# A change to a kernel

A Trainium2 kernel in Tile. Each change is traced through the code before it is run; then its result is given, and at the end why.

## The inputs

From the reference program:

~~~python
D_MODEL = 1024
BATCH = 1
SEQ = 512
DEPTH = 1
SSM_GROUP_CH = 16
SSM_WIDTH = D_MODEL // 2
SSM_GROUPS = SSM_WIDTH // SSM_GROUP_CH
SSM_STATE = 64
DT_MIN = 1e-3
DT_MAX = 1e-1
GMLP_WIDTH = D_MODEL // 2
GMLP_HEADS = 8
GMLP_HEAD_DIM = GMLP_WIDTH // GMLP_HEADS
CHUNK = 128
PROJ_WIDTH = SSM_WIDTH + 2 * GMLP_WIDTH + 2 * D_MODEL
N_EXPERTS = 32
TOP_K = 4
D_EXPERT = D_MODEL
SWIGLU_LIMIT = 7.0
SWIGLU_ALPHA = 1.702
ROUTE_BLOCK = 128
N_MOD = 6
EPS = 1e-6
kernel_name = 'hybrid_s5_gmlp_moe_block'
_first_inputs = setup_inputs
_narrow_inputs = setup_inputs
~~~

The reference program's inputs, by name, type and shape:

~~~text
x: float32 [1, 512, 1024]
c: float32 [1, 1024]
ada_w: float32 [1, 1024, 6144]
ada_b: float32 [1, 6144]
norm1_g: float32 [1, 1024]
w_in: float32 [1, 1024, 3584]
ssm_a_re: float32 [1, 32, 64]
ssm_a_im: float32 [1, 32, 64]
ssm_log_dt: float32 [1, 32]
ssm_b_re: float32 [1, 32, 64, 16]
ssm_b_im: float32 [1, 32, 64, 16]
ssm_c_re: float32 [1, 32, 16, 64]
ssm_c_im: float32 [1, 32, 16, 64]
ssm_d: float32 [1, 512]
ssm_glu_w: float32 [1, 512, 512]
ssm_glu_b: float32 [1, 512]
w_branch_a: float32 [1, 512, 1024]
gmlp_ln_g: float32 [1, 512]
gmlp_ln_b: float32 [1, 512]
gmlp_ws: float32 [1, 8, 128, 128]
gmlp_bs: float32 [1, 8, 128]
w_branch_b: float32 [1, 512, 1024]
w_out: float32 [1, 1024, 1024]
norm2_g: float32 [1, 1024]
router_w: float32 [1, 1024, 32]
router_b: float32 [1, 32]
moe_w_in: float32 [1, 32, 1024, 2048]
moe_b_in: float32 [1, 32, 2048]
moe_w_out: float32 [1, 32, 1024, 1024]
moe_b_out: float32 [1, 32, 1024]
final_g: float32 [1024]
~~~

## The kernel

This version passes the check below. Parts that the changes do not touch are left out, as marked.

~~~python
import math
from contextlib import ExitStack, nullcontext
import concourse.bass as bass
import concourse.tile as tile
from concourse import mybir
from concourse.bass import ds
from concourse._compat import with_exitstack
F32 = mybir.dt.float32
F32R = mybir.dt.float32r
BF16 = mybir.dt.bfloat16
I32 = mybir.dt.int32
U32 = mybir.dt.uint32
AF = mybir.ActivationFunctionType
OP = mybir.AluOpType
MAGIC = 12582912.0
TWO_PI_A = 6.28125
TWO_PI_B = 0.0019350051879882812
TWO_PI_C = 2.0 * math.pi - TWO_PI_A - TWO_PI_B
INV_TWO_PI = 1.0 / (2.0 * math.pi)
LN2_A = 0.693359375
LN2_B = math.log(2.0) - LN2_A
EPS = 1e-6
RSQRT_MAGIC = 1597463007.0
S, D = 512, 1024
NE, TOPK, DE = 32, 4, 1024
SLOT = 32
NBMAX = S // SLOT
LIMIT, ALPHA = 7.0, 1.702
def dap(src, offset, dims):
    return bass.AP(tensor=src.tensor, offset=src.offset + offset, ap=dims)
@with_exitstack
def tile_hybrid_block(ctx: ExitStack, tc: tile.TileContext, x, c, ada_w, ada_b, norm1_g, w_in,
# ... lines 33 to 37 left out
    v, sc, pe, gp = nc.vector, nc.scalar, nc.tensor, nc.gpsimd
    PS = bass.MemoryType.PSUM
    const = ctx.enter_context(tc.tile_pool(name="const", bufs=1))
    big = ctx.enter_context(tc.tile_pool(name="big", bufs=nh))
    dram = ctx.enter_context(tc.tile_pool(name="dram", bufs=1, space=bass.MemoryType.DRAM))
    front = ExitStack()
    sm = front.enter_context(tc.tile_pool(name="sm", bufs=1))
    sst = ExitStack()
    ssm = sst.enter_context(tc.tile_pool(name="ssm", bufs=1, side="right"))
    wst = ExitStack()
    wsp = wst.enter_context(tc.tile_pool(name="wsp", bufs=3))
    psg = front.enter_context(tc.tile_pool(name="psg", bufs=4, space=PS))
    psm = front.enter_context(tc.tile_pool(name="psm", bufs=4, space=PS))
    def H(shape, dt=F32, name="h"):
        return big.tile(shape, dt, tag="H", name=name)
    def G():
        return psg.tile([128, 512], F32, tag="g", name="g")
    def M():
        return psm.tile([128, 512], F32, tag="m", name="m")
    def dump(name, ap):
        if dbg is not None and name in dbg:
            gp.dma_start(dbg[name], ap)
    jp = sm.tile([128, 128], I32, name="jp")
    gp.iota(jp, pattern=[[1, 128]], base=0, channel_multiplier=-1)
    ident = const.tile([128, 128], F32, name="ident")
    v.tensor_scalar(ident, jp, 0.0, None, op0=OP.is_equal)
    halfpi = const.tile([128, 1], F32, name="halfpi")
    v.memset(halfpi, math.pi / 2)
    iota_c = sm.tile([128, 128], F32, name="iota_c")
    gp.iota(iota_c, pattern=[[1, 128]], base=0, channel_multiplier=0,
            allow_small_or_imprecise_dtypes=True)
    cR = sm.tile([8, 128], F32, name="cR")
    nc.sync.dma_start(cR, dap(c, 0, [[128, 8], [1, 128]]))
    def quarter_rows(src, offset, eng):
        t = wsp.tile([128, 256], F32, tag="rb", bufs=3, name="rb")
        for q in range(4):
            eng.dma_start(t[32 * q:32 * q + 32, :], dap(src, offset + 256 * q, [[0, 32], [1, 256]]))
        return t
    r_b1 = quarter_rows(ada_b, 1024, nc.scalar)
    r_b0 = quarter_rows(ada_b, 0, nc.scalar)
    r_g1 = quarter_rows(norm1_g, 0, nc.scalar)
    def ada_load(vec):
        t = []
        for kk in range(4):
            w = H([128, 2, 1024], name="adaw")
            nc.sync.dma_start(w, dap(ada_w, 2 * kk * 128 * 6144 + vec * 1024,
                                     [[6144, 128], [128 * 6144, 2], [1, 1024]]))
            t.append(w)
        return t
    xt = []
    for i in range(2):
# ... lines 89 to 102 left out
    def wload(src, width, k0, nk, col):
        w = H([128, nk, 512], name="wraw")
        nc.sync.dma_start(w, dap(src, k0 * 128 * width + col,
                                 [[width, 128], [128 * width, nk], [1, 512]]))
        return w
    def wloads(src, width, K, col):
        return [wload(src, width, k0, 4, col) for k0 in range(0, K, 4)]
    raw_in = [wloads(w_in, 3584, 8, 512 * g) for g in range(3)]
    rt = ssm.tile([128, 128], F32, name="rt")
    v.memset(rt, 0.0)
    sml = ssm.tile([128, 34], F32, name="sml")
# ... lines 114 to 123 left out
    def rsqrt_of(dst, ms, pool, n):
        t = pool.tile([128, n], F32, tag="rs_t", bufs=2, name="rs_t")
        u = pool.tile([128, n], F32, tag="rs_u", bufs=2, name="rs_u")
        v.tensor_scalar(t, ms, EPS, None, op0=OP.add)
        v.tensor_scalar(dst.bitcast(I32), t.bitcast(I32), -0.5, RSQRT_MAGIC, op0=OP.mult, op1=OP.add)
        for _ in range(3):
            v.tensor_mul(u, dst, dst)
            v.tensor_mul(u, u, t)
            v.tensor_scalar(u, u, -0.5, 1.5, op0=OP.mult, op1=OP.add)
            v.tensor_mul(dst, dst, u)
    ssq8, ssq = sm.tile([128, 2, 4], F32, name="ssq8"), sm.tile([128, 4], F32, name="ssq")
# ... lines 135 to 139 left out
    rstd1 = sm.tile([128, 4], F32, name="rstd1")
# ... lines 141 to 144 left out
    def split(dst_hi, dst_lo, src, lo=v):
        sc.activation(dst_hi, src, AF.Copy)
        lo.tensor_sub(dst_lo, src, dst_hi)
    def tt(shape, name):
        return ssm.tile([128] + list(shape), F32, name=name)
# ... lines 150 to 153 left out
    are, aim = cols[:, 0:16], cols[:, 16:32]
    keep = sm.tile([128, 12], F32, name="keep")
# ... lines 156 to 161 left out
    v.tensor_scalar(kk_, kk_, MAGIC, None, op0=OP.subtract)
    v.tensor_scalar(kk_, kk_, -1000.0, 1000.0, op0=OP.max, op1=OP.min)
    v.scalar_tensor_tensor(ff_, kk_, -LN2_A, ldt, op0=OP.mult, op1=OP.add)
    v.scalar_tensor_tensor(ff_, kk_, -LN2_B, ff_, op0=OP.mult, op1=OP.add)
    v.tensor_scalar(ff_, ff_, -1.0, 1.0, op0=OP.max, op1=OP.min)
    pw = tt([16], "pw")
    v.tensor_scalar(pw, ff_, 1.0 / 5040.0, None, op0=OP.mult)
    for n in (720.0, 120.0, 24.0, 6.0, 2.0, 1.0):
        v.scalar_tensor_tensor(pw, pw, 1.0 / n, ff_, op0=OP.add, op1=OP.mult)
    v.tensor_scalar(kk_, kk_, -127.0, 127.0, op0=OP.max, op1=OP.min)
    v.tensor_scalar(kk_, kk_, 127.0, 8388608.0, op0=OP.add, op1=OP.mult)
    ki = ssm.tile([128, 16], I32, name="ki")
# ... lines 174 to 179 left out
    def reduce_angle(dst, src, kt):
        v.tensor_scalar(kt, src, INV_TWO_PI, MAGIC, op0=OP.mult, op1=OP.add)
        v.tensor_scalar(kt, kt, MAGIC, None, op0=OP.subtract)
        v.scalar_tensor_tensor(dst, kt, -TWO_PI_A, src, op0=OP.mult, op1=OP.add)
        v.scalar_tensor_tensor(dst, kt, -TWO_PI_B, dst, op0=OP.mult, op1=OP.add)
        v.scalar_tensor_tensor(dst, kt, -TWO_PI_C, dst, op0=OP.mult, op1=OP.add)
        v.tensor_scalar(dst, dst, -math.pi, math.pi, op0=OP.max, op1=OP.min)
    r1 = tt([16], "r1")
    reduce_angle(r1, th, t1)
    em, ta = tt([16], "em"), tt([16], "ta")
    v.tensor_scalar(ta, aa, -100.0, 100.0, op0=OP.max, op1=OP.min)
    v.tensor_scalar(ta, ta, 1.0 / 64.0, None, op0=OP.mult)
    v.tensor_scalar(em, ta, 1.0 / math.factorial(13), None, op0=OP.mult)
# ... lines 193 to 203 left out
    LB = tt([2, 4, 16], "LB")
    LC = tt([2, 4, 16], "LC")
# ... lines 206 to 209 left out
    def cmul(dr, di, ar, ai, br, bi, p, q):
        v.tensor_mul(p, ar, br)
        v.tensor_mul(q, ai, bi)
        v.tensor_sub(dr, p, q)
        v.tensor_mul(p, ar, bi)
        v.tensor_mul(q, ai, br)
        v.tensor_add(di, p, q)
# ... lines 217 to 239 left out
    CB = tt([2, 4, 16], "CB")
# ... lines 241 to 256 left out
    cT = sm.tile([128, 8], F32, name="cT")
    sc.activation(cT, cps[:, 0:8], AF.Silu)
    cTr = sm.tile([128, 8, 32], F32, name="cTr")
    v.tensor_copy(cTr, cT.unsqueeze(2).to_broadcast([128, 8, 32]))
    def ada_vec(vec, w):
        ps = M()
        for k in range(8):
            for q in range(4):
                pe.matmul(ps[32 * q:32 * q + 32, 0:256], cTr[:, k, :],
                          w[k // 2][:, k % 2, 256 * q:256 * q + 256], start=(k == 0), stop=(k == 7))
        return ps
    def to_cols(row, name):
        ps = M()
        for j in range(2):
            pe.transpose(ps[:, 128 * j:128 * j + 128], row[:, 128 * j:128 * j + 128], ident)
        col = sm.tile([128, 8], F32, name=name)
        v.tensor_copy(col.rearrange("p (q j) -> p q j", j=2),
                      ps[:, 0:256].rearrange("p (j q r) -> p q j r", j=2, q=4)[:, :, :, 0])
        return col
    with tc.high_priority():
        rv = wsp.tile([128, 512], F32, tag="t2", bufs=2, name="rv")[:, 0:256]
        ps = ada_vec(1, ada1)
        v.scalar_tensor_tensor(rv, ps[:, 0:256], 1.0, r_b1, op0=OP.add, op1=OP.add)
        rv1 = wsp.tile([128, 512], F32, tag="t2", bufs=2, name="rv")[:, 0:256]
        v.tensor_mul(rv1, rv, r_g1)
        a1 = to_cols(rv1, "a1")
        rv = wsp.tile([128, 512], F32, tag="t2", bufs=2, name="rv")[:, 0:256]
# ... lines 284 to 288 left out
        for k in range(8):
# ... lines 290 to 293 left out
            h32 = wsp.tile([128, 512], F32, tag="t2", bufs=2, name="h32")
# ... lines 295 to 299 left out
    def product(src, width, col, acts, channel_major, evac, staggered=False, raws=None, lo=v):
        K = len(acts)
# ... lines 302 to 304 left out
        def step(kp, m):
            whi, wlo = ws[kp]
            ms = slice(128 * m, 128 * m + 128)
            for kk in range(2):
                k = 2 * kp + kk
# ... lines 310 to 317 left out
        for kp in range(K // 2):
            raw = raws[kp // 2][:, 2 * (kp % 2):2 * (kp % 2) + 2, :]
            whi = wsp.tile([128, 2, 512], F32R, tag="whi", name="whi")
            wlo = wsp.tile([128, 2, 512], F32R, tag="wlo", name="wlo")
# ... lines 322 to 331 left out
    us = dram.tile([512, 4, 128], F32, name="us")
    zs = dram.tile([512, 4, 128], F32, name="zs")
    def evac_u(m, ps):
        t = wsp.tile([128, 4, 128], F32, tag="t2", bufs=2, name="uT")
        sc.activation(t, ps.rearrange("p (c t) -> p t c", t=4), AF.Copy)
        gp.dma_start(us[128 * m:128 * m + 128], t)
# ... lines 338 to 346 left out
    def expand(dre, dim, coef, xre, xim, tmp, k0, neg):
        def cc(i):
            return coef[:, i, :, k0:k0 + 4].rearrange("p t k -> p k t").unsqueeze(3).to_broadcast([128, 4, 4, 16])
        def xx(a_):
            return a_[:, k0:k0 + 4].unsqueeze(2).to_broadcast([128, 4, 4, 16])
        re, im, p, q = [tmp[:, n].rearrange("p (k t h) -> p k t h", k=4, t=4) for n in range(4)]
        v.tensor_mul(p, cc(0), xx(xre))
# ... lines 354 to 367 left out
    kps = psm.tile([128, 512], F32, tag="m", name="kps")
    BT = [H([128, 16, 128], name="BT") for _ in range(2)]
# ... lines 370 to 383 left out
    pidx = ssm.tile([128, 4], F32, name="pidx")
    pi = sm.tile([128, 2], I32, name="pi")
# ... lines 386 to 397 left out
    IM = H([128, 16, 4, 32], name="IM")
# ... lines 399 to 401 left out
    CC = [H([128, 16, 128], name="CC") for _ in range(2)]
    for qd in range(4):
        ex = H([128, 2, 4, 256], name="ex")
        qs = slice(4 * qd, 4 * qd + 4)
        expand(CC[0][:, qs], CC[1][:, qs], LC, csel[:, 0], csel[:, 1], ex[:, 1], 4 * qd, True)
    ct, st = H([128, 16, 128], name="ct"), H([128, 16, 128], name="st")
# ... lines 408 to 410 left out
    for pr in range(16):
        v.scalar_tensor_tensor(st[:, pr], iota_c, phh[:, pr:pr + 1], ct[:, pr], op0=OP.mult, op1=OP.subtract)
        v.scalar_tensor_tensor(st[:, pr], iota_c, phl[:, pr:pr + 1], st[:, pr], op0=OP.mult, op1=OP.add)
    v.tensor_scalar(st, st, -0.5, 0.5, op0=OP.max, op1=OP.min)
    sc.activation(ct, st, AF.Abs)
    sc.activation(ct, ct, AF.Sin, scale=-6.2831845, bias=halfpi)
# ... lines 417 to 426 left out
    U = H([128, 16, 128], name="U")
# ... lines 428 to 431 left out
    for qd in range(4):
# ... lines 433 to 447 left out
        for a in range(2):
            for j in range(4):
                js = slice(128 * j, 128 * j + 128)
                v.tensor_tensor_scan(wk[:, 2 + a, js], e4[:, k0 + j:k0 + j + 1].to_broadcast([128, 128]),
                                     wk[:, a, js], 0.0, op0=OP.mult, op1=OP.add)
        ss = wsp.tile([128, 2, 4, 129], F32, tag="ss", bufs=1, name="ss")
        v.memset(ss[:, :, :, 0:1], 0.0)
# ... lines 455 to 479 left out
    if upto < 2:
        wst.close()
        sst.close()
        front.close()
        return
    sig = {}
    def gate(g, half, lo):
        sig[g, half] = t = H([128, 4, 512], name="sig")
        product(w_in, 3584, 1536 + 1024 * g + 512 * half, hT, True,
                lambda m, ps, t=t: sc.activation(t[:, m], ps, AF.Sigmoid), lo=lo)
    rows4 = dram.tile([4, 1024], F32, name="rows4")
    def ada_row(vec, r):
        rb_ = quarter_rows(ada_b, 1024 * vec, gp)
        ps = ada_vec(vec, ada_load(vec))
        rv = wsp.tile([128, 512], F32, tag="t2", bufs=2, name="rv")[:, 0:256]
        if vec == 4:
            g2_ = quarter_rows(norm2_g, 0, gp)
            v.scalar_tensor_tensor(rv, ps[:, 0:256], 1.0, rb_, op0=OP.add, op1=OP.add)
            v.tensor_mul(rv, rv, g2_)
        else:
            v.tensor_add(rv, ps[:, 0:256], rb_)
        gp.dma_start(dap(rows4, 1024 * r, [[256, 4], [1, 256]]), rv[0:128:32, :])
# ... lines 502 to 516 left out
    bst, mv = sm.tile([128, 4, 6], F32, name="bst"), sm.tile([128, 4, 2], F32, name="mv")
# ... lines 518 to 520 left out
    rstdv = sm.tile([128, 4], F32, name="rstdv")
# ... lines 522 to 526 left out
    for hh in range(4):
        ps = M()
        for j in range(2):
            hd = 2 * hh + j
            hs = slice(64 * hd, 64 * hd + 64)
            o = ps[:, 256 * j:256 * j + 256].rearrange("p (n c) -> p n c", n=4)
            pe.matmul(o, wsr[:, 1, hd], gv[:, :, hs], start=True, stop=True)
# ... lines 534 to 547 left out
    mc = ctx.enter_context(tc.tile_pool(name="mc", bufs=1, side="right", reuse_waits="tile"))
# ... lines 549 to 559 left out
    qsel = mc.tile([128, 3, 128], F32, bufs=1, name="qsel")
    esel = mc.tile([128, 16], F32, bufs=1, name="esel")
# ... lines 562 to 584 left out
    def evac_glu(m, ps):
        t = wsp.tile([128, 512], F32, tag="t2", bufs=2, name="gs")
        sc.activation(t, ps, AF.Sigmoid, bias=glu_bc[:, m:m + 1])
        v.tensor_mul(zt[:, m], t, zt[:, m])
        split(ahi[:, m], alo[:, m], zt[:, m])
# ... lines 590 to 593 left out
    mlo = [H([128, 4, 512], F32R, name="mlo") for _ in range(2)]
    aT = [(ahi[:, k], alo[:, k]) for k in range(4)]
    for half in range(2):
        def evac_a(m, ps, half=half):
            t = sig[0, half][:, m]
            tv = t.rearrange("p (c t) -> p c t", t=4)
            v.tensor_mul(tv, ps.rearrange("p (t c) -> p c t", t=4), tv)
            mm = wsp.tile([128, 512], F32, tag="t2", bufs=2, name="mm")
            v.tensor_add(mm, t, sig[1, half][:, m])
            split(mhi[half][:, m], mlo[half][:, m], mm)
            if half == 0 and m == 0:
                dump("m0", mm)
        product(w_branch_a, 1024, 512 * half, aT, True, evac_a, raws=raw_a[half])
    mT = [(mhi[k // 4][:, k % 4], mlo[k // 4][:, k % 4]) for k in range(8)]
    W = {}
    def weight_loads():
        for e in range(n_exp):
            W[e] = ([], [])
            for k in range(8):
                t = H([128, 2, 1024], name="wi")
                nc.sync.dma_start(t, dap(moe_w_in, (e * 1024 + 128 * k) * 2048, [[2048, 128], [1, 2048]]))
                W[e][0].append(t)
# ... lines 616 to 623 left out
    def prefetch(upto_):
        while loaded[0] < upto_ and next(loads, 1) is None:
            loaded[0] += 1
# ... lines 627 to 635 left out
    gate2q = mc.tile([128, 256], F32, bufs=1, name="gate2q")
    gate2h = mc.tile([128, 512], F32, bufs=1, name="gate2h")
    for q in range(4):
        nc.scalar.dma_start(gate2q[32 * q:32 * q + 32], dap(rows4, 3072 + 256 * q, [[0, 32], [1, 256]]))
    for q in range(2):
        nc.scalar.dma_start(gate2h[64 * q:64 * q + 64], dap(rows4, 3072 + 512 * q, [[0, 64], [1, 512]]))
    acc = dram.tile([S + 64, 1024], F32, name="acc")
    hrow = dram.tile([S, 1024], F32, name="hrow")
    acc4, acc2 = acc.rearrange("t (q d) -> (t q) d", q=4), acc.rearrange("t (q d) -> (t q) d", q=2)
    hrow4, hrow2 = hrow.rearrange("t (q d) -> (t q) d", q=4), hrow.rearrange("t (q d) -> (t q) d", q=2)
    misc = H([128, 2048], name="misc")
    zrow, mk16 = misc[:, 0:512], misc[:, 1024:1536].rearrange("p (a e) -> p a e", e=32)
    prod16 = misc[:, 1536:2048].rearrange("p (a e) -> p a e", e=32)
    gp.memset(zrow, 0.0)
    gp.dma_start(dap(acc, S * 1024, [[512, 128], [1, 512]]), zrow)
    rw = misc[:, 512:768].rearrange("p (k e) -> p k e", k=8)
    gp.dma_start(rw, dap(router_w, 0, [[32, 128], [128 * 32, 8], [1, 32]]))
    rb = misc[:, 768:800]
    gp.dma_start(rb, dap(router_b, 0, [[0, 128], [1, 32]]))
    tri = sm.tile([128, 128], BF16, name="tri")
    v.tensor_scalar(tri, jp, 0.0, None, op0=OP.is_gt)
    ones = sm.tile([128, 128], BF16, name="ones")
    v.memset(ones, 1.0)
    pidf = sm.tile([128, 3], F32, name="pidf")
    pii = sm.tile([128, 2], I32, name="pii")
    v.tensor_scalar(pii[:, 0:1], pi[:, 0:1], 5, None, op0=OP.arith_shift_right)
    v.tensor_scalar(pii[:, 1:2], pi[:, 0:1], 6, None, op0=OP.arith_shift_right)
    v.tensor_copy(pidf[:, 0:1], pi[:, 0:1])
    v.tensor_copy(pidf[:, 1:3], pii)
    ptok, pq, pj2 = [pidf[:, n:n + 1] for n in range(3)]
    offs = mc.tile([128, 4], F32, name="offs")
    v.tensor_scalar(offs[:, 0:1], pq, -4.0, None, op0=OP.add)
    v.tensor_sub(offs[:, 1:2], ptok, pq)
    v.tensor_scalar(offs[:, 1:2], offs[:, 1:2], float(4 * S + 4), None, op0=OP.add)
    v.tensor_scalar(offs[:, 2:3], pj2, -2.0, None, op0=OP.add)
    v.tensor_sub(offs[:, 3:4], ptok, pj2)
    v.tensor_scalar(offs[:, 3:4], offs[:, 3:4], float(2 * S + 2), None, op0=OP.add)
    iota_r = misc[:, 800:928]
    rvt = H([128, 2048], F32R, name="rvt")
    rv = rvt[:, 0:1536].rearrange("p (a n e) -> p a n e", n=3, e=32)
    rep64 = sm.tile([128, 128], F32R, name="rep64")
    rep32 = [rvt[:, 1536 + 128 * j:1664 + 128 * j] for j in range(4)]
    gp.iota(iota_r, pattern=[[0, 2], [1, 64]], base=0, channel_multiplier=0,
            allow_small_or_imprecise_dtypes=True)
    v.tensor_scalar(rep64, iota_r, ptok, None, op0=OP.is_equal)
    gp.iota(iota_r, pattern=[[0, 4], [1, 32]], base=0, channel_multiplier=0,
            allow_small_or_imprecise_dtypes=True)
    for j in range(4):
        v.tensor_scalar(rep32[j], iota_r, 32.0 * j, ptok, op0=OP.add, op1=OP.is_equal)
    tok4 = sm.tile([128, 4, 4], F32, name="tok4")
    for i in range(4):
        v.tensor_scalar(tok4[:, i], ptok.to_broadcast([128, 4]), float(128 * i + 1), None, op0=OP.add)
    oh = H([128, 16, 128], F32R, name="oh")
    h2s = [H([128, 2, 1024], name="h2") for _ in range(2)]
    h2t = H([128, 2, 1024], name="h2t")
    ssq2, rstd2 = sm.tile([128, 2, 4], F32, name="ssq2"), sm.tile([128, 4], F32, name="rstd2")
    lg = sm.tile([128, 4, 32], F32, name="lg")
    m8, i8 = sm.tile([128, 4, 8], F32, name="m8"), sm.tile([128, 4, 8], U32, name="i8")
    def squares(i, j):
        sc.activation(misc[:, 1024 + 512 * (i % 2):1536 + 512 * (i % 2)], x2[i // 2][:, i % 2, 512 * j:512 * j + 512],
                      AF.Square, scale=1.0 / 32.0, accum_out=ssq2[:, j, i:i + 1])
    def evac_o(half):
        def f(m, ps):
            hs = slice(512 * half, 512 * half + 512)
            t = wsp.tile([128, 512], F32, tag="t2", bufs=2, name="og")
            v.tensor_mul(t, ps, gate1[:, hs])
            xx = x2[m // 2][:, m % 2, hs]
            v.tensor_add(xx, t, xx)
            if half:
                token_tile(m)
            else:
                squares(m, 0)
        return f
    def token_tile(i):
        prefetch(pf[i])
        xx = x2[i // 2][:, i % 2]
        gp.dma_start(acc[128 * i:128 * i + 128], xx)
        squares(i, 1)
        t, u = [sm.tile([128, 1], F32, tag=n, bufs=2, name=n) for n in ("rs1", "rs2")]
        y = rstd2[:, i:i + 1]
        v.tensor_scalar(t, ssq2[:, 0, i:i + 1], ssq2[:, 1, i:i + 1], EPS, op0=OP.add, op1=OP.add)
        v.tensor_scalar(y.bitcast(I32), t.bitcast(I32), -0.5, RSQRT_MAGIC, op0=OP.mult, op1=OP.add)
        v.tensor_scalar(t, t, -0.5, None, op0=OP.mult)
        for _ in range(3):
            v.tensor_scalar(u, y, y, t, op0=OP.mult, op1=OP.mult)
            v.scalar_tensor_tensor(y, u, 1.5, y, op0=OP.add, op1=OP.mult)
        h2, hT_ = h2s[i // 2][:, i % 2], h2t[:, i % 2]
        for j in range(2):
            js = slice(512 * j, 512 * j + 512)
            v.scalar_tensor_tensor(h2[:, js], xx[:, js], y, g2row[:, js], op0=OP.mult, op1=OP.mult)
            (gp if i < 3 else v).tensor_add(h2[:, js], h2[:, js], sh2row[:, js])
            ps = M()
            for k in range(4):
                pe.transpose(ps[:, 128 * k:128 * k + 128], h2[:, 512 * j + 128 * k:512 * j + 128 * k + 128], ident)
            sc.activation(hT_[:, js], ps, AF.Copy)
        gp.dma_start(hrow[128 * i:128 * i + 128], h2)
        lps = M()
        for k in range(8):
            pe.matmul(lps[:, 0:32], hT_[:, 128 * k:128 * k + 128], rw[:, k], start=(k == 0), stop=(k == 7))
        v.tensor_add(lg[:, i], lps[:, 0:32], rb)
        v.max(m8[:, i], lg[:, i])
        v.max_index(i8[:, i], m8[:, i], lg[:, i])
    product(w_out, 1024, 0, mT, False, evac_o(0), raws=raw_o)
    product(w_out, 1024, 512, mT, False, evac_o(1), staggered=True)
    dump("x2", x2[0][:, 0])
    wst.close()
    idf = sm.tile([128, 16], F32, name="idf")
    v.tensor_copy(idf.rearrange("p (i k) -> p i k", k=4), i8[:, :, 0:4])
    i32 = iota_c[:, 0:32].unsqueeze(1).to_broadcast([128, 16, 32])
    v.tensor_tensor(mk16, idf.unsqueeze(2).to_broadcast([128, 16, 32]), i32, op=OP.is_equal)
    msk = sm.tile([128, 4, 32], BF16, name="msk")
    with nc.allow_low_precision("sums of four zeros or ones"):
        v.reduce_sum(msk, mk16.rearrange("p (i k) e -> p i e k", k=4), axis=mybir.AxisListType.X)
    pps, cps = M(), M()
    for i in range(4):
        o = pps[:, 32 * i:32 * i + 32]
        pe.matmul(o, tri, msk[:, i], start=True, stop=(i == 0))
        for j in range(i):
            pe.matmul(o, ones, msk[:, j], start=False, stop=(j == i - 1))
    for j in range(4):
        pe.matmul(cps[:, 0:32], ones, msk[:, j], start=(j == 0), stop=(j == 3))
    v.tensor_mul(prod16.rearrange("p (i k) e -> p i k e", k=4), mk16.rearrange("p (i k) e -> p i k e", k=4),
                 pps[:, 0:128].rearrange("p (i e) -> p i e", e=32).unsqueeze(2).to_broadcast([128, 4, 4, 32]))
    pos = mc.tile([128, 16], F32, name="pos")
    v.reduce_sum(pos, prod16, axis=mybir.AxisListType.X)
    ex_, wsum = sm.tile([128, 4, 4], F32, name="ex_"), sm.tile([128, 4], F32, name="wsum")
    v.tensor_sub(ex_, m8[:, :, 0:4], m8[:, :, 0:1].to_broadcast([128, 4, 4]))
    sc.activation(ex_, ex_, AF.Exp)
    v.reduce_sum(wsum, ex_, axis=mybir.AxisListType.X)
    v.reciprocal(wsum, wsum)
    v.tensor_mul(ex_, ex_, wsum.unsqueeze(2).to_broadcast([128, 4, 4]))
    whl = sm.tile([128, 2, 16], F32R, name="whl")
    exf = ex_.rearrange("p i k -> p (i k)")
    v.tensor_copy(whl[:, 0], exf)
    v.tensor_sub(whl[:, 1], exf, whl[:, 0].bitcast(F32))
    for n, val in enumerate((tok4.rearrange("p i k -> p (i k)"), whl[:, 0].bitcast(F32), whl[:, 1].bitcast(F32))):
        v.tensor_mul(rv[:, :, n], mk16, val.unsqueeze(2).to_broadcast([128, 16, 32]))
    rt = ctx.enter_context(tc.tile_pool(name="rt", bufs=1, side="right", reuse_waits="tile"))
    tab0 = rt.tile([128, 32, 3, 3], I32, name="tab0")
    tabl = rt.tile([128, 32, NBMAX - 4, 3], I32, name="tabl")
    nbt = rt.tile([1, 32], I32, name="nbt")
    nbf = sm.tile([1, 32], F32, name="nbf")
    v.tensor_scalar(nbf, cps[0:1, 0:32], 1.0 / SLOT, (SLOT - 1) / (2.0 * SLOT), op0=OP.mult, op1=OP.add)
    v.tensor_scalar(nbf, nbf, MAGIC, MAGIC, op0=OP.add, op1=OP.subtract)
    v.tensor_copy(nbt, nbf)
    def slots(ch, io, ps_, pool):
        t = ps_()
        for n in range(16):
            v.tensor_scalar(oh[:, n], io, float(128 * ch), pos[:, n:n + 1], op0=OP.add, op1=OP.is_equal)
            pe.matmul(t[:, 0:96], oh[:, n], rv[:, n].rearrange("p a e -> p (a e)"), start=(n == 0), stop=(n == 15))
        r = pool.tile([128, 96], F32R, tag="slt", bufs=1, name="slt")
        sc.activation(r, t[:, 0:96], AF.Copy)
        return r
    def tables(r, reps, tab, halves, ps_, pool):
        N = len(reps)
        ps = ps_()
        for n, rep in enumerate(reps):
            pe.matmul(ps[:, 96 * n:96 * n + 96], rep, r, start=True, stop=True)
        pv = ps[:, 0:96 * N].rearrange("p (n v e) -> p n v e", n=N, v=3)
        iv, em = [pool.tile([128, 4, 32], F32, tag=n, bufs=1, name=n)[:, 0:N] for n in ("iv", "em")]
        tv = tab.rearrange("p e n w -> p n e w")
        parts = ([(slice(0, 1), 2.0, 2)] if halves else []) + [(slice(int(halves), N), 4.0, 0)]
        v.tensor_scalar(em, pv[:, :, 0], 0.0, None, op0=OP.is_equal)
        for sl, mul, o in parts:
            v.tensor_scalar(iv[:, sl], pv[:, sl, 0], mul, offs[:, o:o + 1], op0=OP.mult, op1=OP.add)
        v.scalar_tensor_tensor(tv[:, :, :, 0], em, 8192.0, iv, op0=OP.mult, op1=OP.add)
        for sl, mul, o in parts:
            v.scalar_tensor_tensor(tv[:, sl, :, 1], em[:, sl], offs[:, o + 1:o + 2], iv[:, sl], op0=OP.mult, op1=OP.add)
        v.reduce_sum(tv[:, :, :, 2].bitcast(F32), pv[:, :, 1:3].rearrange("p n v e -> p n e v"),
                     axis=mybir.AxisListType.X)
    xab = [rt.tile([128, 512], F32, name=f"xab{a}") for a in range(2)]
    xcd = [[rt.tile([128, 256], F32, name=f"xcd{a}{b}") for b in range(2)] for a in range(2)]
    xlo = rt.tile([128, 256], F32, name="xlo")
    for t in xab + xcd[0] + xcd[1] + [xlo]:
        gp.memset(t, 0.0)
    iota_l = misc[:, 1536:1664]
    v.tensor_copy(iota_l, iota_c)
    tables(slots(0, iota_c, M, sm), [rep64, rep32[2], rep32[3]], tab0, True, M, sm)
    if upto < 3:
        front.close()
        return
    front.close()
    mo = ctx.enter_context(tc.tile_pool(name="mo", bufs=2, reuse_waits="tile"))
    pab = ctx.enter_context(tc.tile_pool(name="pab", bufs=1, space=PS, reuse_waits="tile"))
    pcd = ctx.enter_context(tc.tile_pool(name="pcd", bufs=2, space=PS, reuse_waits="tile"))
    pst = ctx.enter_context(tc.tile_pool(name="pst", bufs=2, space=PS, reuse_waits="tile"))
    def PT():
        return pst.tile([128, 512], F32, tag="pt", name="pt")
    def gather(dst, rows_, idx, n):
        gp.indirect_dma_start(out=dst, out_offset=None, in_=rows_,
                              in_offset=bass.IndirectOffsetOnAxis(ap=idx, axis=0),
                              bounds_check=n * S - 1, oob_is_err=False)
    def gather_all(e):
        gather(xab[e % 2], hrow2, tab0[:, e, 0, 0:1], 2)
        for b in range(2):
            gather(xcd[e % 2][b], hrow4, tab0[:, e, 1 + b, 0:1], 4)
    def transposed(src, n, tag, bufs):
        ps = PT()
        for j in range(n):
            pe.transpose(ps[:, 128 * j:128 * j + 128], src[:, 128 * j:128 * j + 128], ident)
        t = mo.tile([128, n, 128], F32, tag=tag, bufs=bufs, name=tag)
        sc.activation(t.rearrange("p a b -> p (a b)"), ps[:, 0:128 * n], AF.Copy)
        return t
    def swiglu(g, u, act, sg):
        v.tensor_scalar(g, g, LIMIT, None, op0=OP.min)
        sc.activation(sg, g, AF.Sigmoid, scale=ALPHA)
        v.tensor_scalar(u, u, -LIMIT, LIMIT, op0=OP.max, op1=OP.min)
        v.tensor_mul(sg, g, sg)
        v.scalar_tensor_tensor(act, u, 1.0, sg, op0=OP.add, op1=OP.mult)
    def biased(o, s_, n, cols_, first=True):
        return pe.matmul(o, s_, bhl[:, n, cols_], start=first, stop=False)
    def ab_up(xT, wi, sel, n):
        p = pab.tile([128, 2, 512], F32, tag="pu", name="pu")
        for u in range(2):
            m = biased(p[:, u], sel[:, 1 + u], n, slice(0, 512))
            if u == 0:
                tc.keep_in_program_order(m)
        for k, u in [(k, u) for k in range(4) for u in range(2)] + [(k, u) for u in range(2) for k in range(4, 8)]:
            for g in range(2):
                pe.matmul(p[64 * g:64 * g + 64, u, :].rearrange("p (a b) -> p a b", a=2),
                          xT[:, k % 4, 64 * (k // 4):64 * (k // 4) + 64],
                          wi[k][:, :, 512 * g + 256 * u:512 * g + 256 * u + 256], start=False, stop=(k == 7))
        return p
    def ab_down(aT, wo, sel, n):
        p = pab.tile([128, 512], F32, tag="pd", name="pd")
        for u in range(2):
            biased(p[:, 256 * u:256 * u + 256], sel[:, 1 + u], n, slice(512, 768), u == 0)
        for i, k in enumerate((0, 1, 4, 5, 2, 3, 6, 7)):
            g_, j_ = divmod(k, 4)
            for g in range(2):
                pe.matmul(p[64 * g:64 * g + 64, :], aT[j_ // 2][:, j_ % 2, 64 * g_:64 * g_ + 64],
                          wo[k // 2][:, k % 2, 512 * g:512 * g + 512], start=False, stop=(i == 7))
        return p
    def PC():
        return pcd.tile([128, 512], F32, tag="pc", name="pc")
    def c_up(x_, act, wi, sel, n):
        xT, p = transposed(x_, 2, "xc", 2), PC()
        biased(p, sel[:, 0], n, slice(0, 512))
        for k in range(8):
            for g in range(4):
                pe.matmul(p[32 * g:32 * g + 32, :].rearrange("p (a b) -> p a b", a=2),
                          xT[:, k % 2, 32 * (k // 2):32 * (k // 2) + 32], wi[k][:, :, 256 * g:256 * g + 256],
                          start=False, stop=(k == 7))
        sg = mo.tile([128, 256], F32, tag="sg", bufs=2, name="sg")
        swiglu(p[:, 0:256], p[:, 256:512], act, sg)
    def c_down(act, wo, sel, n, row):
        aT, p = transposed(act, 2, "ac", 2), PC()
        biased(p[:, 0:256], sel[:, 0], n, slice(512, 768))
        for k in range(8):
            for g in range(4):
                pe.matmul(p[32 * g:32 * g + 32, 0:256], aT[:, k % 2, 32 * (k // 2):32 * (k // 2) + 32],
                          wo[k // 2][:, k % 2, 256 * g:256 * g + 256], start=False, stop=(k == 7))
        y = mo.tile([128, 256], F32, tag="yc", bufs=2, name="yc")
        v.scalar_tensor_tensor(y, p[:, 0:256], row[:, 2:3].bitcast(F32), gate2q, op0=OP.mult, op1=OP.mult)
        give(y, acc4, row[:, 1:2])
    def give(y, rows_, icol):
        gp.indirect_dma_start(out=rows_, out_offset=bass.IndirectOffsetOnAxis(ap=icol, axis=0),
                              in_=y, in_offset=None, compute_op=OP.add)
    def late_cols(e, ib):
        t = mo.tile([128, 3], I32, tag="lc", bufs=1, name="lc")
        v.tensor_copy(t, tabl[:, e, ds(ib - 4, 1), :].rearrange("p o w -> p (o w)"))
        return t
    late = dram.tile([NBMAX, 128, 256], F32, name="late")
    def of(ib):
        return late[ds(ib, 1)].rearrange("o p d -> (o p) d")
    gather_all(0)
    for ch in range(1, 4):
        tables(slots(ch, iota_l, PT, mo), rep32, tabl[:, :, 4 * ch - 4:4 * ch], False, PT, mo)
    if dbg is not None:
        dump("nbf", nbf)
        for n_, t_, w_ in (("tab0", tab0, 288), ("tabl", tabl, 1152)):
            if n_ in dbg:
                td = h2s[0].rearrange("p a b -> p (a b)")[:, 0:w_]
                tr_ = t_.rearrange("p e n w -> p (e n) w")
                for w2 in range(3):
                    v.tensor_copy(td.rearrange("p (m w) -> p m w", w=3)[:, :, w2],
                                  tr_[:, :, w2].bitcast(F32) if w2 == 2 else tr_[:, :, w2])
                dump(n_, td)
        if "hrow" in dbg:
            gp.dma_start(h2s[1][:, 0], hrow[0:128])
            dump("hrow", h2s[1][:, 0])
    prefetch(24)
    for e in range(n_exp):
        wi, wo = W[e]
        if e + 1 < n_exp:
            gather_all(e + 1)
        n = e // 16
        nb = nc.values_load(nbt[0:1, e:e + 1], min_val=0, max_val=NBMAX)
        sel = mo.tile([128, 3, 128], F32R, tag="sel", bufs=2, name="sel")
        v.tensor_scalar(sel, qsel, esel[:, e % 16:e % 16 + 1], None, op0=OP.mult)
        xT = transposed(xab[e % 2], 4, "xab", 1)
        x_ = xcd[e % 2] + [xlo]
        rows_ = [tab0[:, e, 1], tab0[:, e, 2], tabl[:, e, 0]]
        act = [mo.tile([128, 256], F32, tag=f"act{b}", bufs=1, name="act") for b in range(3)]
        def up(b):
            if b == 2:
                gather(xlo, hrow4, rows_[2][:, 0:1], 4)
            c_up(x_[b], act[b], wi, sel, n)
        def up_late():
            with tc.For_i(5, nb, 1) as ib:
                gather(xlo, hrow4, late_cols(e, ib)[:, 0:1], 4)
                al = mo.tile([128, 256], F32, tag="yc", bufs=2, name="al")
                c_up(xlo, al, wi, sel, n)
                gp.dma_start(of(ib), al)
        def down(b):
            c_down(act[b], wo, sel, n, rows_[b])
        def down_late():
            with tc.For_i(5, nb, 1) as ib:
                al = mo.tile([128, 256], F32, tag="yc", bufs=2, name="al")
                gp.dma_start(al, of(ib))
                c_down(al, wo, sel, n, late_cols(e, ib))
        def more(f, late_f, b=0):
            with tc.If(nb > b + 2):
                if b < 3:
                    f(b)
                    more(f, late_f, b + 1)
                else:
                    late_f()
        p = ab_up(xT, wi, sel, n)
        ab = mo.tile([128, 512], F32, tag="ab", bufs=1, name="ab")
        sg = mo.tile([128, 512], F32, tag="sab", bufs=1, name="sab")
        for j in range(2):
            js = slice(256 * j, 256 * j + 256)
            swiglu(p[:, j, 0:256], p[:, j, 256:512], ab[:, js], sg[:, js])
        more(up, up_late)
        aT = [transposed(ab[:, 256 * j:256 * j + 256], 2, "aab", 2) for j in range(2)]
        pd = ab_down(aT, wo, sel, n)
        yo = mo.tile([128, 512], F32, tag="yab", bufs=1, name="yab")
        v.scalar_tensor_tensor(yo, pd, tab0[:, e, 0, 2:3].bitcast(F32), gate2h, op0=OP.mult, op1=OP.mult)
        give(yo, acc2, tab0[:, e, 0, 1:2])
        more(down, down_late)
        if e + 2 < n_exp:
            prefetch(12 * (e + 3))
    fg = H([128, 1024], name="fg")
    nc.sync.dma_start(fg, dap(final_g, 0, [[0, 128], [1, 1024]]))
    fs, fr = mo.tile([128, 4], F32, bufs=1, name="fs"), mo.tile([128, 4], F32, bufs=1, name="fr")
    for i in range(4):
        t = H([128, 2, 1024], name="fin")
        nc.sync.dma_start(t[:, 0], acc[128 * i:128 * i + 128])
        sc.activation(t[:, 1], t[:, 0], AF.Square, scale=1.0 / 32.0, accum_out=fs[:, i:i + 1])
        rsqrt_of(fr[:, i:i + 1], fs[:, i:i + 1], mo, 1)
        v.scalar_tensor_tensor(t[:, 1], t[:, 0], fr[:, i:i + 1], fg, op0=OP.mult, op1=OP.mult)
        nc.sync.dma_start(dap(out, i * 128 * 1024, [[1024, 128], [1, 1024]]), t[:, 1])
_INS = ['x', 'c', 'ada_w', 'ada_b', 'norm1_g', 'w_in', 'ssm_a_re', 'ssm_a_im', 'ssm_log_dt',
        'ssm_b_re', 'ssm_b_im', 'ssm_c_re', 'ssm_c_im', 'ssm_d', 'ssm_glu_w', 'ssm_glu_b',
        'w_branch_a', 'gmlp_ln_g', 'gmlp_ln_b', 'gmlp_ws', 'gmlp_bs', 'w_branch_b', 'w_out',
        'norm2_g', 'router_w', 'router_b', 'moe_w_in', 'moe_b_in', 'moe_w_out', 'moe_b_out',
        'final_g']
def kernel(**inputs):
    import numpy as np
    import concourse.bacc as bacc
    from concourse.bass_utils import run_bass_kernel_spmd
    nc = bacc.Bacc("TRN2", target_bir_lowering=False, num_devices=1)
    arrays, args = {}, []
    for name in _INS:
        a = np.ascontiguousarray(inputs[name])
        arrays[f"in_{name}"] = a
        args.append(nc.dram_tensor(f"in_{name}", a.shape, mybir.dt.from_np(a.dtype),
                                   kind="ExternalInput").ap())
    args.append(nc.dram_tensor("out", (1, S, D), F32, kind="ExternalOutput").ap())
    with tile.TileContext(nc) as tc:
        tile_hybrid_block(tc, *args)
    r = run_bass_kernel_spmd(nc, [arrays], core_ids=[0])
    return r.results[0]["out"]
~~~

## The check

Each version is built for the chip and then run in the instruction-level simulator with its race detector on. The run must end, and the outputs must be finite and agree with the reference within bounds. A version can fail by a data race, a semaphore race, a deadlock, NaN or inf, wrong values, a read of memory that it has not written, or a refusal by the build. The simulator fills memory that was never written with NaN and refuses most reads of bytes that still belong to an earlier tile. Tile gives a tile its slot at its first write; tiles of one tag take their slots in the order in which the code first writes them, while other ready work may be reordered; a deadlock over slots is found when the kernel is built. The race detector takes semaphore waits and drains, with what follows from them, as order. Queue order serves between TensorE's matmuls and transposes, except in the row-tile case below; on another engine it does not order a compute instruction's write after an earlier compute instruction's read, whatever the distance. It also counts as data races, when nothing orders them, two engines on one PSUM bank and 32-partition quadrant, reads included; two matmuls from different row tiles of one tiling mode into one bank and quadrant; and two Pool instructions in which different Q7 cores both read or both write the same 16 partitions, the cores being counted from each operand's start partition. A wait on an engine's compute instruction covers its earlier compute instructions. Most reads of SBUF or PSUM bytes last written under another tensor's name are refused, padding included.

## Change 1, to the kernel above

~~~diff
--- before.py
+++ after.py
@@ -836,23 +836,26 @@
         t = mo.tile([128, n, 128], F32, tag=tag, bufs=bufs, name=tag)
         sc.activation(t.rearrange("p a b -> p (a b)"), ps[:, 0:128 * n], AF.Copy)
         return t
-    def swiglu(g, u, act, sg):
-        v.tensor_scalar(g, g, LIMIT, None, op0=OP.min)
+    def swiglu(p, tag, act_tag, act_bufs):
+        g, u, sg = [mo.tile([128, 256], F32, tag=t + tag, bufs=1, name=t) for t in ("g", "u", "s")]
+        act = mo.tile([128, 256], F32, tag=act_tag, bufs=act_bufs, name="act")
+        v.tensor_scalar(g, p[:, 0:256], LIMIT, None, op0=OP.min)
         sc.activation(sg, g, AF.Sigmoid, scale=ALPHA)
-        v.tensor_scalar(u, u, -LIMIT, LIMIT, op0=OP.max, op1=OP.min)
-        v.tensor_mul(sg, g, sg)
-        v.scalar_tensor_tensor(act, u, 1.0, sg, op0=OP.add, op1=OP.mult)
+        v.tensor_scalar(u, p[:, 256:512], -LIMIT, LIMIT, op0=OP.max, op1=OP.min)
+        v.tensor_mul(g, g, sg)
+        v.scalar_tensor_tensor(act, u, 1.0, g, op0=OP.add, op1=OP.mult)
+        return act
     def biased(o, s_, n, cols_, first=True):
         return pe.matmul(o, s_, bhl[:, n, cols_], start=first, stop=False)
     def ab_up(xT, wi, sel, n):
-        p = pab.tile([128, 2, 512], F32, tag="pu", name="pu")
+        p = [pab.tile([128, 512], F32, tag=f"pu{u}", name="pu") for u in range(2)]
         for u in range(2):
-            m = biased(p[:, u], sel[:, 1 + u], n, slice(0, 512))
+            m = biased(p[u], sel[:, 1 + u], n, slice(0, 512))
             if u == 0:
                 tc.keep_in_program_order(m)
         for k, u in [(k, u) for k in range(4) for u in range(2)] + [(k, u) for u in range(2) for k in range(4, 8)]:
             for g in range(2):
-                pe.matmul(p[64 * g:64 * g + 64, u, :].rearrange("p (a b) -> p a b", a=2),
+                pe.matmul(p[u][64 * g:64 * g + 64, :].rearrange("p (a b) -> p a b", a=2),
                           xT[:, k % 4, 64 * (k // 4):64 * (k // 4) + 64],
                           wi[k][:, :, 512 * g + 256 * u:512 * g + 256 * u + 256], start=False, stop=(k == 7))
         return p
@@ -868,7 +871,7 @@
         return p
     def PC():
         return pcd.tile([128, 512], F32, tag="pc", name="pc")
-    def c_up(x_, act, wi, sel, n):
+    def c_up(x_, wi, sel, n, out=("actc", 3)):
         xT, p = transposed(x_, 2, "xc", 2), PC()
         biased(p, sel[:, 0], n, slice(0, 512))
         for k in range(8):
@@ -876,8 +879,7 @@
                 pe.matmul(p[32 * g:32 * g + 32, :].rearrange("p (a b) -> p a b", a=2),
                           xT[:, k % 2, 32 * (k // 2):32 * (k // 2) + 32], wi[k][:, :, 256 * g:256 * g + 256],
                           start=False, stop=(k == 7))
-        sg = mo.tile([128, 256], F32, tag="sg", bufs=2, name="sg")
-        swiglu(p[:, 0:256], p[:, 256:512], act, sg)
+        return swiglu(p, "c", *out)
     def c_down(act, wo, sel, n, row):
         aT, p = transposed(act, 2, "ac", 2), PC()
         biased(p[:, 0:256], sel[:, 0], n, slice(512, 768))
@@ -926,17 +928,15 @@
         xT = transposed(xab[e % 2], 4, "xab", 1)
         x_ = xcd[e % 2] + [xlo]
         rows_ = [tab0[:, e, 1], tab0[:, e, 2], tabl[:, e, 0]]
-        act = [mo.tile([128, 256], F32, tag=f"act{b}", bufs=1, name="act") for b in range(3)]
+        act = [None] * 3
         def up(b):
             if b == 2:
                 gather(xlo, hrow4, rows_[2][:, 0:1], 4)
-            c_up(x_[b], act[b], wi, sel, n)
+            act[b] = c_up(x_[b], wi, sel, n)
         def up_late():
             with tc.For_i(5, nb, 1) as ib:
                 gather(xlo, hrow4, late_cols(e, ib)[:, 0:1], 4)
-                al = mo.tile([128, 256], F32, tag="yc", bufs=2, name="al")
-                c_up(xlo, al, wi, sel, n)
-                gp.dma_start(of(ib), al)
+                gp.dma_start(of(ib), c_up(xlo, wi, sel, n, ("yc", 2)))
         def down(b):
             c_down(act[b], wo, sel, n, rows_[b])
         def down_late():
@@ -952,13 +952,9 @@
                 else:
                     late_f()
         p = ab_up(xT, wi, sel, n)
-        ab = mo.tile([128, 512], F32, tag="ab", bufs=1, name="ab")
-        sg = mo.tile([128, 512], F32, tag="sab", bufs=1, name="sab")
-        for j in range(2):
-            js = slice(256 * j, 256 * j + 256)
-            swiglu(p[:, j, 0:256], p[:, j, 256:512], ab[:, js], sg[:, js])
+        ab = [swiglu(t, "ab", "act", 2) for t in p]
         more(up, up_late)
-        aT = [transposed(ab[:, 256 * j:256 * j + 256], 2, "aab", 2) for j in range(2)]
+        aT = [transposed(ab[j], 2, "aab", 2) for j in range(2)]
         pd = ab_down(aT, wo, sel, n)
         yo = mo.tile([128, 512], F32, tag="yab", bufs=1, name="yab")
         v.scalar_tensor_tensor(yo, pd, tab0[:, e, 0, 2:3].bitcast(F32), gate2h, op0=OP.mult, op1=OP.mult)
~~~

### Trace

**Step 1. The diff, hunk by hunk.**
- `swiglu` takes one PSUM half `p`. It makes `g`, `u`, `s` from `mo` (tags `gab/uab/sab` or `gc/uc/sc`, one slot each), makes `act` under a tag the caller names, and returns it. The clamps now go to SBUF.
- `ab_up` makes two one-bank PSUM tiles, `pu0` and `pu1`, instead of one two-bank tile `pu`. Its matmul outputs index `p[u]`.
- `c_up` loses its `act` argument, gains `out=("actc", 3)`, and returns the act tile. Tag `sg` disappears.
- In the expert loop, `act` becomes a Python list that `up(b)` fills. `up_late` stores the returned tile, tag `yc` with two slots.
- `ab` becomes a list of two [128, 256] tiles, tag `act` with two slots, and `transposed(ab[j], ...)` reads them.

**Step 2. Operands of the new `swiglu`.** `v.tensor_scalar(g, p[:, 0:256], LIMIT, None, op0=OP.min)` has one PSUM input and an SBUF fp32 output, legal for VectorE. `sc.activation(sg, g, ...)` reads and writes SBUF. `u` reads columns 256:512 of the same bank. `tensor_mul(g, g, sg)` and the last `scalar_tensor_tensor(act, u, 1.0, g)` use only SBUF inputs, all starting at partition 0, so the different-quadrant hang of the Trainium skill's page "VectorE: DVE Perf Modes" cannot arise. No GpSimd operand touches PSUM. The operands are legal.

**Step 3. Is the arithmetic the same?** Old: g = min(g, 7), sg = sigmoid(1.702 g), u clamped, sg = g·sg, act = (u+1)·sg. New: the product lands in `g` instead of `sg`, and the last line reads `g`. In-place is elementwise. ScalarE reads `g` before VectorE overwrites it, and `tensor_mul` consumes ScalarE's result `sg`, so the wait on that result also covers the read of `g`. The values agree.

**Step 4. PSUM banks and accumulation.** Before: `pu` 2 banks, `pd` 1, `pc` 2, `pt` 2, together 7. After: `pu0` 1, `pu1` 1, and the rest unchanged, again 7 of 8.
For u = 0 and u = 1, `biased(p[u], sel[:, 1 + u], n, slice(0, 512))` with `start=True` writes 128 partitions × 512 columns, the whole bank, so first_mm clears all four quadrants there and sets every bit. Each later matmul has `start=False`. At k = 0, g = 0 it writes partitions 0..63; at g = 1, 64..127; the width is 2 × 256 = 512. At k = 7 the `stop` falls on the last contribution of each half. The old tile also kept its halves in separate banks, so no group clears another's bits. All contract over 128 rows, so no two are different row tiles.

**Step 5. Does VectorE read one half while TensorE writes into that bank?** The matmul list runs u = 0 for k = 4..7, then u = 1. `swiglu(p[0])` may run while TensorE fills `pu1`, but those are separate banks. `pu0` for the next expert gets its slot only after both reads of the earlier `pu0` release it. Tile generates those waits. No collision follows.

**Step 6. Does `keep_in_program_order(m)` on u = 0 only leave `pu1` able to block?** Formerly that matmul was also the first write of both banks. Now the first write of `pu1` is the u = 1 bias matmul, which may be scheduled earlier. It needs `sel` of that expert, `bhl`, and the `pu1` slot, which the previous expert releases in `swiglu(p[1])`. If expert e+1 takes `pu1` early, nothing left in expert e needs `pu1` any more: its down path uses `pd`, `pc`, `pt`. `sel` has two slots and is not taken by the PSUM write. No cycle forms.

**Step 7. Slots for the ab part.** Expert 0, j = 0: `gab`, `sab`, `uab` and `act` slot 0 are written. At j = 1, `gab` waits until the j = 0 final operation has read `g` and `u`; `sab` waits for `tensor_mul`. Those earlier operations need nothing from j = 1. `act` takes slot 1. Both `act` tiles are released by the PE transposes into `aab`, which has two slots. A middle expert, e = 16, j = 0 needs an `act` slot that the transposes of expert 15 free, and these come earlier in code order. The last expert, e = 31, is alike. One slot per temporary serializes; it does not lock.

**Step 8. Slots for the conditional part.** `up(0)`, `up(1)`, `up(2)` write three `actc` tiles inside nested Ifs, and `down(0..2)` read them inside Ifs on the same `nb`. Three slots hold all three together. Expert e+1's three writes need slots that the three downs of expert e free, and those come earlier. The old layout held three one-slot tags over the same span. Is a tile read when its writer was skipped? `down(b)` is guarded by `nb > b + 2`, as `up(b)` is, so nb = 3 gives only b = 0 in both. `gc`, `uc`, `sc` live and die within one `c_up`, and the next nested `c_up` comes after them.

**Step 9. The late loop.** `up_late` evaluates `of(ib)`, an access pattern on `late`, then `c_up(..., ("yc", 2))`, then emits the DMA from the returned tile. The tile is fully written, [128, 256], before the store reads it. One `yc` tile is live per trip, with two slots. In `down_late` `al` and `y` take the two slots, and that code is unchanged. For nb = 5 the loop is empty; for nb = 6 it runs ib = 5 in both directions, so `late` is read only where written.

**Step 10. Python binding and names.** Inside the comprehension `tag=t + tag` reads the function's `tag`. `down(b)` reads `act[b]` after `more(up, up_late)` has traced every `up`, so no `None` reaches `transposed`. `out` in `c_up` shadows the kernel output only within that function; the final store uses the outer one. New tags collide with none printed for `mo` (`xab`, `aab`, `yab`, `xc`, `ac`, `yc`, `lc`, `iv`, `em`, `slt`, `sel`, `fs`, `fr`, `rs_t`, `rs_u`). No bytes are read under a different tile's name: each act tile is written and read through one object.

**Step 11. Space.** Removed: `act0..2` 3 KiB, `ab` 2, `sab` 2, `sg` 2, together 9 KiB per partition. Added: ab temporaries 3, `act` 2, c temporaries 3, `actc` 3, together 11 KiB. Growth is 2 KiB. `nh` is in a left-out line, so the total cannot be formed; the front pools, freed before `mo` opens, include `sm`. A residual doubt remains.

**Step 12. Weighing.** No place led to a failure. The riskiest new access is the `actc` tile carried from one conditional to another; `act[b] = c_up(x_[b], wi, sel, n)` under the same `nb` guard as `down(b)`, with `("actc", 3)`, closes it. The unformable space total comes next. The forecast is that the check is met.

Verdict before the run: it passes the check (chance of passing: 84 in 100).

### Result

The version passed the check.

## Why change 1 passed

A near version deadlocked:

~~~text
DeadlockException: Deadlock detected!
Tile act_3588 (needed by I-3545, BassTileConditionalBlock from kernel.py::948) is waiting for a slot of tag 'actc' of pool 'mo' (bufs=3); only 1 of that tag's slots is held (by act_3539), but this control-flow block can't start until as many are free as its body uses.
If the tiles on a line above must be live at the same time, raise bufs= for their tag or give some of them another tag.
  line 992, in kernel: with tile.TileContext(nc) as tc:
~~~

From that version to this one:

~~~diff
--- before.py
+++ after.py
@@ -837,7 +837,7 @@
         sc.activation(t.rearrange("p a b -> p (a b)"), ps[:, 0:128 * n], AF.Copy)
         return t
-    def swiglu(p, tag, bufs, bufs_out=1):
-        g, u, sg = [mo.tile([128, 256], F32, tag=t + tag, bufs=bufs, name=t) for t in ("g", "u", "s")]
-        act = mo.tile([128, 256], F32, tag="act" + tag, bufs=bufs_out, name="act")
+    def swiglu(p, tag, act_tag, act_bufs):
+        g, u, sg = [mo.tile([128, 256], F32, tag=t + tag, bufs=1, name=t) for t in ("g", "u", "s")]
+        act = mo.tile([128, 256], F32, tag=act_tag, bufs=act_bufs, name="act")
         v.tensor_scalar(g, p[:, 0:256], LIMIT, None, op0=OP.min)
         sc.activation(sg, g, AF.Sigmoid, scale=ALPHA)
@@ -872,5 +872,5 @@
     def PC():
         return pcd.tile([128, 512], F32, tag="pc", name="pc")
-    def c_up(x_, wi, sel, n):
+    def c_up(x_, wi, sel, n, out=("actc", 3)):
         xT, p = transposed(x_, 2, "xc", 2), PC()
         biased(p, sel[:, 0], n, slice(0, 512))
@@ -880,5 +880,5 @@
                           xT[:, k % 2, 32 * (k // 2):32 * (k // 2) + 32], wi[k][:, :, 256 * g:256 * g + 256],
                           start=False, stop=(k == 7))
-        return swiglu(p, "c", 1, 3)
+        return swiglu(p, "c", *out)
     def c_down(act, wo, sel, n, row):
         aT, p = transposed(act, 2, "ac", 2), PC()
@@ -937,5 +937,5 @@
             with tc.For_i(5, nb, 1) as ib:
                 gather(xlo, hrow4, late_cols(e, ib)[:, 0:1], 4)
-                gp.dma_start(of(ib), c_up(xlo, wi, sel, n))
+                gp.dma_start(of(ib), c_up(xlo, wi, sel, n, ("yc", 2)))
         def down(b):
             c_down(act[b], wo, sel, n, rows_[b])
@@ -953,5 +953,5 @@
                     late_f()
         p = ab_up(xT, wi, sel, n)
-        ab = [swiglu(t, "ab", 1, 2) for t in p]
+        ab = [swiglu(t, "ab", "act", 2) for t in p]
         more(up, up_late)
         aT = [transposed(ab[j], 2, "aab", 2) for j in range(2)]
~~~

It could most easily have broken at the entry to the nested blocks of `more(up, up_late)`. By the message, a control-flow block cannot start until as many slots of a tag are free as its body uses.

In the near version `c_up` always wrote tag `actc`, three slots, through `return swiglu(p, "c", 1, 3)`, and the late loop called the same `c_up(xlo, wi, sel, n)`. The block nested after `up(0)` then contained the tiles of `up(1)`, `up(2)` and the late loop: three uses. `act[0]`, likely `act_3539`, was already held, and `down(0)`, which frees it, comes only after that block. Two slots were free where three were needed, so the build stopped.

In this version `c_up(xlo, wi, sel, n, ("yc", 2))` moves the late tile to `yc`. The same block uses two `actc` slots beside the held one, and the one inside it uses one beside two held. The outermost uses three, and the previous expert's `down` calls free those. The late tile is read by its own store in the same trip, so nothing holds it for a later `down`.

The kernel before the change was protected by separate tags `act0`, `act1`, `act2` and by `al` on `yc`.

On a chip. No chip run of this version is shown, and a pass in the simulator leaves that open.

The trace in hindsight. Steps 8 and 9 decided it: three `actc` tiles live together, with the late tile on `yc`. Step 8 counted live tiles but not what each nested block needs at entry, which is the rule of the message; its count still fits, with two needed and two free after `up(0)`.

Step 6 is false in "that matmul was also the first write of both banks": `biased(p[:, u], ...)` at u = 0 wrote only the bank of `p[:, 0]`, though it took the slot of the two-bank tile.

The recounts of 7 PSUM banks and of 9 against 11 KiB hold. Step 11 rested on left-out lines for the total; the pass settles that the build found space, and step 6's doubt about a slot cycle.

To carry over. When tiles that outlive nested conditional blocks come to share one tag, count for each block the slots its whole body uses, late loop included, plus those that other tiles already hold from outside until after it, and keep the sum within `bufs`.
